# A change to a kernel

A Trainium2 kernel in Tile for eight cores. Each change is traced through the code before it is run; then its result is given, and at the end why.

## The inputs

From the reference program:

~~~python
D_MODEL = 1024
BATCH = 1
SEQ = 1024
DEPTH = 1
D_MIX = D_MODEL
POOL_WINDOWS = (2, 4, 8, 16)
POOL_GROUPS = len(POOL_WINDOWS)
POOL_CH = 64
POOL_WIDTH = POOL_GROUPS * POOL_CH
MAX_WIN = max(POOL_WINDOWS)
HGRN_WIDTH = D_MIX - POOL_WIDTH
HGRN_HEAD_DIM = 128
HGRN_HEADS = HGRN_WIDTH // HGRN_HEAD_DIM
CHUNK = 64
D_FF = 4 * D_MODEL
RMS_EPS = 1e-5
IN_WIDTH = POOL_WIDTH + 4 * HGRN_WIDTH
kernel_name = "hymba_pool_hgrn2_hybrid"
_drawn_inputs = setup_float32
def setup_float32(seed: int = 0) -> dict:
    key = jax.random.key(0)
    ks = jax.random.split(key, 12)
    f32 = jnp.float32
    x = jax.random.normal(ks[0], (BATCH, SEQ, D_MODEL), f32)
    norm_mix_g = 1.0 + 0.05 * jax.random.normal(ks[1], (DEPTH, D_MODEL), f32)
    w_in = jax.random.normal(ks[2], (DEPTH, D_MODEL, IN_WIDTH), f32) * D_MODEL ** -0.5
    pool_w = jax.random.normal(ks[3], (DEPTH, POOL_GROUPS, POOL_CH, POOL_CH), f32) * POOL_CH ** -0.5
    pool_scale = 1.0 + 0.1 * jax.random.normal(ks[4], (DEPTH, POOL_WIDTH), f32)
    hgrn_lb_logits = 0.5 * jax.random.normal(ks[5], (DEPTH, HGRN_WIDTH), f32)
    hgrn_norm_g = 1.0 + 0.05 * jax.random.normal(ks[6], (DEPTH, HGRN_WIDTH), f32)
    w_out = jax.random.normal(ks[7], (DEPTH, D_MIX, D_MODEL), f32) * D_MIX ** -0.5
    norm_mlp_g = 1.0 + 0.05 * jax.random.normal(ks[8], (DEPTH, D_MODEL), f32)
    w_up = jax.random.normal(ks[9], (DEPTH, D_MODEL, D_FF), f32) * D_MODEL ** -0.5
    w_down = jax.random.normal(ks[10], (DEPTH, D_FF, D_MODEL), f32) * D_FF ** -0.5
    final_norm_g = 1.0 + 0.05 * jax.random.normal(ks[11], (D_MODEL,), f32)
    return {"x": x, "norm_mix_g": norm_mix_g, "w_in": w_in, "pool_w": pool_w,
            "pool_scale": pool_scale, "hgrn_lb_logits": hgrn_lb_logits,
            "hgrn_norm_g": hgrn_norm_g, "w_out": w_out, "norm_mlp_g": norm_mlp_g,
            "w_up": w_up, "w_down": w_down, "final_norm_g": final_norm_g}
def setup_float32(seed=0):
    import zlib
    import numpy as np
    out = dict(_drawn_inputs(seed))
    spreads = {}
    factors = {}
    for name, (base, spread) in spreads.items():
        noise = np.random.default_rng([zlib.crc32(name.encode()), seed]).standard_normal(out[name].shape)
        drawn = base * np.exp(spread * noise) if base else spread * noise
        out[name] = __import__('jax').numpy.asarray(drawn.astype(out[name].dtype))
    for name, factor in factors.items():
        out[name] = (out[name] * factor).astype(out[name].dtype)
    return out
def setup_inputs():
    return {k: jnp.asarray(v).astype(jnp.bfloat16) for k, v in setup_float32(0).items()}
~~~

## The kernel

This version passes the check below. Lines that stand in the diff are not repeated here, as marked.

~~~python
import ml_dtypes
import numpy as np
import concourse.bass as bass
from concourse import mybir
from concourse.libnrt import (
    PhysicalAddress,
    get_dma_mask_from_physical,
    logical_to_physical_core_id,
)
BF = mybir.dt.bfloat16
F32 = mybir.dt.float32
ACT = mybir.ActivationFunctionType
OP = mybir.AluOpType
POOL_ENG = mybir.EngineType.Pool
EPS = 1e-5
def input_shard_spec():
    return {
        "x": (None, ("core_a", "core_b"), None),
        "pool_w": (None, "hbm", None, None),
        "pool_scale": (None, "hbm"),
        "hgrn_norm_g": (None, "hbm"),
        "w_up": (None, None, "hbm"),
        "w_down": (None, "hbm", None),
    }
def _level_masks():
    s = np.arange(128)[:, None]
    j = np.arange(64)[None, :]
    cols = []
    for l in range(7):
        m = 1 << l
        cols.append((s // (2 * m) == j // m) & (s % (2 * m) < m))
    return np.concatenate(cols, axis=1).astype(ml_dtypes.bfloat16)
def _core_table():
    t = np.zeros((8, 128, 32), np.float32)
    for r in range(8):
        tg, c = r // 2, r % 2
        for j in range(3):
            live = 1.0 if j < tg else 0.0
            t[r, :, j] = live
            t[r, :, 3 + j] = 1.0 - live
        t[r, :, 6] = 1.0 if tg > 0 else 0.0
        win = np.where(np.arange(128) < 64, (2, 8)[c], (4, 16)[c])
        for k, w in enumerate((2, 4, 8, 16)):
            t[r, :, 7 + k] = win >= w
        t[r, :, 11] = 1.0 / win
# ... lines 46 to 51 stand in the diff
    return PhysicalAddress.from_phys(phys), get_dma_mask_from_physical(arm.pa.phys, phys)
def _bits(mask):
    return bin(mask).count("1")
def _low_bits(mask, n):
    picked = [e for e in range(16) if mask >> e & 1][:n]
    assert len(picked) == n
    return sum(1 << e for e in picked)
def kernel(tc, ins, outs):
    nc = tc.nc
    out = outs[0]
    masks_d = nc.inline_tensor(_level_masks(), name="level_masks")
    ident_d = nc.inline_tensor(np.eye(128).astype(ml_dtypes.bfloat16), name="ident")
    table_d = nc.inline_tensor(_core_table(), name="core_table")
    with (
        tc.sbuf_pool(name="wts", bufs=1) as wp,
# ... lines 67 to 72 stand in the diff
        xt = ap.tile([128, 2, 1024], BF, name="xt")
        xv = ins["x"][0].rearrange("(t p) d -> p t d", p=128)
        for t in range(2):
            nc.sync.dma_start(out=xt[:, t], in_=xv[:, t])
        ident = wp.tile([128, 128], BF, name="ident_sb")
# ... lines 78 to 83 stand in the diff
        wv = ins["w_in"][0].rearrange("(k p) c -> p k c", p=128)
        def load_in(dst, base, width):
            nc.sync.dma_start(
                out=w_in[:, :, dst : dst + width], in_=wv[:, :, bass.ds(c_sp * width + base, width)]
# ... lines 88 to 118 stand in the diff
            out=w_out[:, 1:4],
            in_=ins["w_out"][0, bass.ds(c_sp * 384 + 256, 384), :].rearrange("(k p) n -> p k n", p=128),
# ... lines 121 to 181 stand in the diff
                nc.tensor.matmul(
# ... lines 183 to 213 stand in the diff
            for h in range(3):
                nc.tensor.matmul(
                    ps[:, h], KT[:, h * 2 + c], V[:, c, h * 128 : h * 128 + 128], start=True, stop=True
                )
# ... lines 218 to 236 stand in the diff
                peers = [(tg, *_peer(arm, tg * 2 + me % 2)) for tg in range(4)]
                for tg, pa, mask in sorted(peers, key=lambda q: _bits(q[2])):
                    mine = _low_bits(mask & ~taken, 4)
                    taken |= mine
                    sends.append(
                        bass.RemoteDMATransfer(
                            dma_engine_mask=mine,
                            srcs=[pay[:]],
                            dsts=[bass.Dst(got[:, me // 2], rid=pa.rid, pnc=pa.pnc, write_sem=s_state.sem)],
                            alu_op=bass.HOSTGEN_ALU_COPY,
# ... lines 247 to 288 stand in the diff
                for h in range(3):
                    tok = slice(c * 128, c * 128 + 128)
                    nc.tensor.matmul(ps[:, h], K0[:, h, tok], qr[:, h, tok], start=True, stop=True)
                dg = mp.tile([128, 3, 128], BF, name=f"dg{c}")
                nc.vector.tensor_tensor(
                    dg[:], ps[:], ident[:].unsqueeze(1).broadcast_to([128, 3, 128]), OP.mult
# ... lines 295 to 316 stand in the diff
            cur = uP
# ... lines 318 to 358 stand in the diff
                first = True
                for c in range(2):
                    tok = slice(c * 128, c * 128 + 128)
                    nc.tensor.matmul(
                        ps[:, tok], V[:, c, hs], Dg[c][:, h], start=first, stop=False, skip_group_check=True
                    )
                    first = False
                    for l in range(7):
                        m = 1 << l
                        dst = ps[:, tok].rearrange("p (b two m) -> p b two m", two=2, m=m)[:, :, 1]
                        nc.tensor.matmul(
                            dst, V[:, c, hs], A[h][c][:, l].rearrange("p (b m) -> p b m", m=m),
                            start=False, stop=False, skip_group_check=True,
                        )
# ... lines 373 to 429 stand in the diff
                for k in range(8):
                    nc.tensor.matmul(
                        ps[:], w_up[:, k, f * 128 : f * 128 + 128], h2T[:, k], start=(k == 0), stop=(k == 7)
                    )
# ... lines 434 to 460 stand in the diff
                        cc.wait_inc(semf, 64, acquire=[fin[t][:]])
        late.__exit__(None, None, None)
        ov = out[0].rearrange("(g t p) d -> p g t d", g=4, t=2)
        for t in range(2):
            nc.sync.dma_start(
                out=ov[:, :, t], in_=fin[t][:].rearrange("p g a b -> p g (a b)"), cond=(pid == 0)
            )
~~~

## The check

Each version is built for the chip and then run in the instruction-level simulator with its race detector on. The run must end, and the outputs must be finite and agree with the reference within bounds. A version can fail by a data race, a semaphore race, a deadlock, NaN or inf, wrong values, a read of memory that it has not written, or a refusal by the build. The simulator fills memory that was never written with NaN and refuses most reads of bytes that still belong to an earlier tile. Tile gives a tile its slot at its first write; tiles of one tag take their slots in the order in which the code first writes them, while other ready work may be reordered; a deadlock over slots is found when the kernel is built.

## Change 1, to the kernel above

~~~diff
--- before.py
+++ after.py
@@ -46,6 +46,11 @@
         for i in range(16):
             t[r, :, 16 + i] = 1.0 / (np.minimum(i + 1, win) if tg == 0 else win)
     return t
+def _gate(tc, dma, inst, why):
+    tc.add_manual_dep(
+        dma.ins, inst.ins.name,
+        mybir.DependencyInfo(mybir.DependencyClass.Sync, mybir.DependencyReason.DATA), reason=why,
+    )
 def _peer(arm, rank):
     base = arm.logical - arm.logical % 8
     phys = logical_to_physical_core_id(base + rank, arm.node_id_4, trn_type="TRN2")
@@ -67,6 +72,9 @@
         tc.sbuf_pool(name="act", bufs=1) as ap,
         tc.sbuf_pool(name="rot", bufs=2) as rp,
         tc.psum_pool(name="psum", bufs=8) as pp,
+        tc.manual_schedule(
+            engines={mybir.EngineType.PE, mybir.EngineType.Activation, mybir.EngineType.DVE, POOL_ENG}
+        ),
     ):
         def bank(shape, dt=F32, name="ps"):
             return pp.tile(shape, dt, name=name, tag="ps")
@@ -78,6 +86,7 @@
         nc.scalar.dma_start(out=ident[:], in_=ident_d[:, :])
         gmix = wp.tile([128, 8], BF, name="gmix")
         nc.scalar.dma_start(out=gmix[:], in_=ins["norm_mix_g"].rearrange("o (k p) -> p (o k)", p=128))
+        nc.scalar.preload_act_table_set("sigmoid_and_others")
         pid = nc.sync.partition_id()
         c_sp = nc.sync.snap(pid & 1)
         w_in = wp.tile([128, 8, 1664], BF, name="w_in_sb")
@@ -88,31 +97,32 @@
             )
         F_, V_, Q_, G_, P_ = 0, 384, 768, 1152, 1536
         load_in(F_, 1024, 384)
+        load_in(Q_, 256, 384)
         load_in(P_, 0, 128)
         load_in(V_, 1792, 384)
+        load_in(G_, 2560, 384)
         table = wp.tile([128, 32], F32, name="table")
         pid_pl = nc.gpsimd.partition_id()
         nc.gpsimd.dma_start(out=table[:], in_=table_d[bass.ds(pid_pl, 1), :, :].rearrange("o p f -> p (o f)"))
+        tb = table
         masks = wp.tile([128, 7, 64], BF, name="masks")
         nc.gpsimd.dma_start(out=masks[:], in_=masks_d[:, :].rearrange("p (l j) -> p l j", l=7))
         pscale = wp.tile([128, 1], BF, name="pscale")
         nc.gpsimd.dma_start(out=pscale[:], in_=ins["pool_scale"].rearrange("o p -> p o"))
-        pscale32 = wp.tile([128, 1], F32, name="pscale32")
-        nc.gpsimd.tensor_copy(pscale32[:], pscale[:])
         ghn = wp.tile([128, 3], BF, name="ghn")
         nc.gpsimd.dma_start(out=ghn[:], in_=ins["hgrn_norm_g"].rearrange("o (k p) -> p (o k)", p=128))
         gmlp = wp.tile([128, 8], BF, name="gmlp")
         nc.gpsimd.dma_start(out=gmlp[:], in_=ins["norm_mlp_g"].rearrange("o (k p) -> p (o k)", p=128))
         pw = wp.tile([128, 128], BF, name="pw")
-        nc.gpsimd.memset(pw[:], 0.0)
+        nc.vector.memset(pw[:], 0.0)
         for g in range(2):
             nc.gpsimd.dma_start(out=pw[g * 64 : g * 64 + 64, g * 64 : g * 64 + 64], in_=ins["pool_w"][0, g])
         eps = wp.tile([128, 1], F32, name="eps")
         nc.vector.memset(eps[:], EPS)
         ones = wp.tile([128, 128], BF, name="ones")
-        nc.gpsimd.memset(ones[:], 1.0)
-        load_in(Q_, 256, 384)
-        load_in(G_, 2560, 384)
+        nc.vector.memset(ones[:], 1.0)
+        c_dv = nc.vector.snap(nc.vector.partition_id())
+        halo_slot = nc.gpsimd.snap((pid_pl >> 1) + 3 & 3)
         w_out = wp.tile([128, 4, 1024], BF, name="w_out_sb")
         nc.sync.dma_start(out=w_out[:, 0], in_=ins["w_out"][0, bass.ds(c_sp * 128, 128), :])
         nc.sync.dma_start(
@@ -121,61 +131,81 @@
         )
         w_up = wp.tile([128, 8, 2048], BF, name="w_up_sb")
         uv = ins["w_up"][0].rearrange("(k p) c -> p k c", p=128)
-        for h in range(4):
-            nc.sync.dma_start(out=w_up[:, :, h * 512 : h * 512 + 512], in_=uv[:, :, h * 512 : h * 512 + 512])
         dv = ins["w_down"][0].rearrange("(k p) n -> p k n", p=128)
         w_down = [wp.tile([128, 8, 1024], BF, name="w_down_lo"), None]
-        def load_down(half):
-            for h in range(2):
-                k = half * 8 + h * 4
-                nc.sync.dma_start(out=w_down[half][:, h * 4 : h * 4 + 4], in_=dv[:, k : k + 4])
-        load_down(0)
         gfin = wp.tile([128, 1024], BF, name="gfin")
-        nc.sync.dma_start(out=gfin[:], in_=ins["final_norm_g"][:].unsqueeze(0).broadcast_to([128, 1024]))
-        def rms_rows(src, junk):
-            ss = rp.tile([128, 1], F32, name="ss")
-            nc.scalar.activation(junk if isinstance(junk, bass.AP) else junk[:], src, ACT.Square, accum_out=ss[:])
+        def load_up(h, after):
+            hs = slice(h * 512, h * 512 + 512)
+            _gate(tc, nc.sync.dma_start(out=w_up[:, :, hs], in_=uv[:, :, hs]), after, "exchange first")
+        def load_down(half, h, after):
+            k = half * 8 + h * 4
+            dma = nc.sync.dma_start(out=w_down[half][:, h * 4 : h * 4 + 4], in_=dv[:, k : k + 4])
+            _gate(tc, dma, after, "exchange first")
+        def sum_sq(src, junk, on_act, ss):
+            if on_act:
+                nc.scalar.activation(junk, src, ACT.Square, scale=1.0 / 32, accum_out=ss)
+            else:
+                nc.vector.scalar_tensor_tensor(junk, src, 1.0 / 1024, src, OP.mult, OP.mult, accum_out=ss)
+        def rstd(ss):
             rs = rp.tile([128, 1], F32, name="rs")
-            nc.scalar.activation(rs[:], ss[:], ACT.Sqrt, scale=1.0 / 1024, bias=eps[:])
-            nc.vector.reciprocal(rs[:], rs[:])
+            nc.gpsimd.tensor_scalar(rs[:], ss[:], EPS, -0.5, OP.add, OP.pow)
             return rs
-        def norm_transpose(src, t, gain, dstT):
-            hn = rp.tile([128, 1024], BF, name="hn")
-            rs = rms_rows(src, hn)
-            nc.vector.tensor_scalar(hn[:], src, rs[:], None, OP.mult)
+        def transpose_in(hn, t, gain, dstT):
             ps = bank([128, 8, 128], BF)
             for k in range(8):
                 nc.tensor.transpose(ps[:, k], hn[:, k * 128 : k * 128 + 128], ident[:])
             cols = slice(t * 128, t * 128 + 128)
+            nd = 5
             nc.vector.tensor_tensor(
-                dstT[:, :, cols], ps[:], gain[:].unsqueeze(2).broadcast_to([128, 8, 128]), OP.mult
-            )
+                dstT[:, :nd, cols], ps[:, :nd], gain[:, :nd].unsqueeze(2).broadcast_to([128, nd, 128]), OP.mult
+            )
+            for k in range(nd, 8):
+                nc.scalar.activation(dstT[:, k, cols], ps[:, k], ACT.Copy, scale=gain[:, k : k + 1])
         mix = tc.sbuf_pool(name="mix", bufs=1)
         mp = mix.__enter__()
+        gmix32 = wp.tile([128, 8], F32, name="gmix32")
+        gmlp32 = wp.tile([128, 8], F32, name="gmlp32")
+        pscale32 = wp.tile([128, 1], F32, name="pscale32")
         hT = mp.tile([128, 8, 256], BF, name="hT")
-        for t in range(2):
-            norm_transpose(xt[:, t], t, gmix, hT)
-        def proj_T(off, n=1):
-            ps = bank([128, n, 256])
-            for i in range(n):
-                for k in range(8):
-                    nc.tensor.matmul(
-                        ps[:, i], w_in[:, k, off + i * 128 : off + i * 128 + 128], hT[:, k],
-                        start=(k == 0), stop=(k == 7),
-                    )
+        hns, rss = [], []
+        for t in range(2):
+            hn = rp.tile([128, 1024], BF, name="hn")
+            ss = rp.tile([128, 1], F32, name="ss")
+            sum_sq(xt[:, t], hn[:], t == 0, ss[:])
+            hns.append(hn)
+            rss.append(rstd(ss))
+        nc.scalar.copy(gmix32[:], gmix[:])
+        for t in range(2):
+            nc.vector.tensor_scalar(hns[t][:], xt[:, t], rss[t][:], None, OP.mult)
+        for t in range(2):
+            transpose_in(hns[t], t, gmix32, hT)
+        nc.gpsimd.tensor_copy(pscale32[:], pscale[:])
+        nc.gpsimd.tensor_copy(gmlp32[:], gmlp[:])
+        def proj_T(off):
+            ps = bank([128, 256])
+            for k in range(8):
+                nc.tensor.matmul(
+                    ps[:], w_in[:, k, off : off + 128], hT[:, k], start=(k == 0), stop=(k == 7)
+                )
             return ps
         T0 = mp.tile([128, 3, 256], F32, name="T0")
         K0 = mp.tile([128, 3, 256], BF, name="K0")
         for h in range(3):
             ps = proj_T(F_ + h * 128)
-            nc.scalar.activation(T0[:, h], ps[:, 0], ACT.Sigmoid)
-            nc.scalar.activation(K0[:, h], ps[:, 0], ACT.Sigmoid, scale=-1.0)
+            nc.scalar.activation(T0[:, h], ps[:], ACT.Sigmoid)
+            nc.scalar.activation(K0[:, h], ps[:], ACT.Sigmoid, scale=-1.0)
+        qr = mp.tile([128, 3, 256], BF, name="qr")
+        Q0 = mp.tile([128, 3, 256], BF, name="Q0")
+        for h in range(3):
+            ps = proj_T(Q_ + h * 128)
+            sg = rp.tile([128, 256], BF, name="sg")
+            nc.scalar.activation(sg[:], ps[:], ACT.Sigmoid)
+            nc.vector.tensor_tensor(qr[:, h], ps[:], sg[:], OP.mult)
         pay = ap.tile([128, 404], BF, name="pay")
         uP = mp.tile([128, 16 + 256], BF, name="uP")
-        ps = proj_T(P_)
-        nc.scalar.copy(uP[:, 16:272], ps[:, 0])
-        nc.gpsimd.tensor_copy(pay[:, 388:404], uP[:, 256:272])
+        psP = proj_T(P_)
         V = mp.tile([128, 2, 384], BF, name="V")
+        psV = []
         for t in range(2):
             ps = bank([128, 384])
             for k in range(8):
@@ -183,31 +213,46 @@
                     ps[:], hT[:, k, t * 128 : t * 128 + 128], w_in[:, k, V_ : V_ + 384],
                     start=(k == 0), stop=(k == 7),
                 )
-            nc.scalar.copy(V[:, t], ps[:])
-        Ts, Ks = [T0], [K0]
+            psV.append(ps)
+        def blocks(x, m):
+            return x[:].rearrange("p h t -> p (h t)").rearrange("p (b two m) -> p b two m", two=2, m=m)
+        Ts, Ks, Qs = [T0], [K0], [Q0]
         for l in range(7):
-            m, nb = 1 << l, 768 >> (l + 1)
-            Tl = Ts[l][:].rearrange("p h t -> p (h t)").rearrange("p (b two) -> p b two", two=2)
-            src = Ks[l][:].rearrange("p h t -> p (h t)").rearrange("p (b two m) -> p b two m", two=2, m=m)
-            Kn = mp.tile([128, 3, 256], BF, name=f"K{l + 1}")
-            dst = Kn[:].rearrange("p h t -> p (h t)").rearrange("p (b two m) -> p b two m", two=2, m=m)
-            nc.vector.tensor_tensor(
-                dst[:, :, 0], src[:, :, 0], Tl[:, :, 1:2].broadcast_to([128, nb, m]), OP.mult
-            )
-            nc.scalar.copy(dst[:, :, 1], src[:, :, 1])
+            Tl = blocks(Ts[l], 1)
             Tn = mp.tile([128, 3, 256 >> (l + 1)], F32, name=f"T{l + 1}")
-            nc.vector.tensor_tensor(
-                Tn[:].rearrange("p h t -> p (h t)"), Tl[:, :, 0], Tl[:, :, 1], OP.mult
-            )
-            Ks.append(Kn)
+            nc.gpsimd.tensor_tensor(
+                Tn[:].rearrange("p h t -> p (h t)"), Tl[:, :, 0, 0], Tl[:, :, 1, 0], OP.mult
+            )
             Ts.append(Tn)
         T7 = Ts[7]
+        def climb(X, l, side, name):
+            m, nb = 1 << l, 768 >> (l + 1)
+            src, Tl = blocks(X[l], m), blocks(Ts[l], 1)
+            Xn = mp.tile([128, 3, 256], BF, name=f"{name}{l + 1}")
+            dst = blocks(Xn, m)
+            nc.scalar.copy(dst[:, :, 1 - side], src[:, :, 1 - side])
+            nc.vector.tensor_tensor(
+                dst[:, :, side], src[:, :, side], Tl[:, :, 1 - side].broadcast_to([128, nb, m]), OP.mult
+            )
+            X.append(Xn)
+        for l in range(7):
+            climb(Ks, l, 0, "K")
+            if l == 2:
+                nc.scalar.copy(uP[:, 16:272], psP[:])
+            if l == 3:
+                nc.vector.tensor_tensor(Q0[:], qr[:], T0[:], OP.mult)
+        for t in range(2):
+            nc.scalar.copy(V[:, t], psV[t][:])
+        nc.gpsimd.tensor_copy(pay[:, 388:404], uP[:, 256:272])
+        nc.gpsimd.tensor_tensor(pay[:, 384:387], T7[:, :, 0], T7[:, :, 1], OP.mult)
+        nc.gpsimd.memset(pay[:, 387:388], 0.0)
         ps = bank([128, 6, 128], BF)
         for h in range(3):
             for c in range(2):
                 nc.tensor.transpose(ps[:, h * 2 + c], Ks[7][:, h, c * 128 : c * 128 + 128], ident[:])
         KT = mp.tile([128, 6, 128], BF, name="KT")
         nc.scalar.copy(KT[:], ps[:])
+        climb(Qs, 0, 1, "Q")
         U = []
         for c in range(2):
             ps = bank([128, 3, 128])
@@ -218,19 +263,18 @@
             U.append(ps)
         U0 = mp.tile([128, 3, 128], BF, name="U0")
         nc.scalar.copy(U0[:], U[0][:])
+        climb(Qs, 1, 1, "Q")
         for h in range(3):
             nc.vector.scalar_tensor_tensor(
                 pay[:, h * 128 : h * 128 + 128], U0[:, h], T7[:, h, 1:2], U[1][:, h], OP.mult, OP.add
             )
-        nc.vector.tensor_tensor(pay[:, 384:387], T7[:, :, 0], T7[:, :, 1], OP.mult)
-        nc.gpsimd.memset(pay[:, 387:388], 0.0)
         got = ap.tile([128, 4, 404], BF, name="got")
         oth = [ap.tile([128, 1024], BF, name=f"oth{t}") for t in range(2)]
         dth = [ap.tile([128, 1024], BF, name=f"dth{t}") for t in range(2)]
         fin = [ap.tile([128, 4, 2, 512], BF, name=f"fin{t}") for t in range(2)]
         shared = [got[:], *(b[:] for b in oth), *(b[:] for b in dth), *(b[:] for b in fin)]
-        with tc.collective(replica_groups=[list(range(8))], shared_outs=shared, sems=7) as cc:
-            s_state, s_o0, s_o1, s_d0, s_d1, s_f0, s_f1 = cc.sems
+        with tc.collective(replica_groups=[list(range(8))], shared_outs=shared, sems=8) as cc:
+            s_state, s_o0, s_o1, s_d0, s_d1, s_d2, s_f0, s_f1 = cc.sems
             for arm in tc.SwitchCoreId([POOL_ENG], n=512):
                 me = arm.logical % 8
                 taken, sends = 0, []
@@ -247,42 +291,36 @@
                         )
                     )
                 cc.remote_dma_fused(sends)
+            sent = nc.gpsimd.memset(rp.tile([1, 1], F32, name="sent")[:], 0.0)
+            for h in range(4):
+                load_up(h, sent)
+            for h in range(2):
+                load_down(0, h, sent)
             cc.wait_inc(s_state, 16, acquire=[got[:]])
-            qr = mp.tile([128, 3, 256], BF, name="qr")
-            Q0 = mp.tile([128, 3, 256], BF, name="Q0")
-            for h in range(3):
-                ps = proj_T(Q_ + h * 128)
-                sg = rp.tile([128, 256], BF, name="sg")
-                nc.scalar.activation(sg[:], ps[:, 0], ACT.Sigmoid)
-                nc.vector.tensor_tensor(qr[:, h], ps[:, 0], sg[:], OP.mult)
-            nc.vector.tensor_tensor(Q0[:], qr[:], T0[:], OP.mult)
+            A = [[None, None] for _ in range(3)]
+            sc = [[bank([128, 7, 64]) for c in range(2)] for h in range(3)]
+            def scores(l):
+                m = 1 << l
+                for h in range(3):
+                    for c in range(2):
+                        tok = slice(c * 128, c * 128 + 128)
+                        rhs = Qs[l][:, h, tok].rearrange("p (b two m) -> p b two m", two=2, m=m)[:, :, 1]
+                        nc.tensor.matmul(
+                            sc[h][c][:, l].rearrange("p (b m) -> p b m", m=m), Ks[l][:, h, tok], rhs,
+                            start=True, stop=True,
+                        )
+            scores(0)
+            scores(1)
+            for l in range(2, 7):
+                climb(Qs, l, 1, "Q")
+                scores(l)
+            Q8 = mp.tile([128, 3, 128], BF, name="Q8")
             G1 = mp.tile([128, 3, 256], BF, name="G1")
             for h in range(3):
-                ps = proj_T(G_ + h * 128)
-                sg = rp.tile([128, 256], BF, name="sg")
-                nc.scalar.activation(sg[:], ps[:, 0], ACT.Sigmoid)
-                nc.vector.scalar_tensor_tensor(
-                    G1[:, h], ps[:, 0], ghn[:, h : h + 1], sg[:], OP.mult, OP.mult
-                )
-            Qs = [Q0]
-            for l in range(7):
-                m, nb = 1 << l, 768 >> (l + 1)
-                Tl = Ts[l][:].rearrange("p h t -> p (h t)").rearrange("p (b two) -> p b two", two=2)
-                src = Qs[l][:].rearrange("p h t -> p (h t)").rearrange("p (b two m) -> p b two m", two=2, m=m)
-                Qn = mp.tile([128, 3, 256], BF, name=f"Q{l + 1}")
-                dst = Qn[:].rearrange("p h t -> p (h t)").rearrange("p (b two m) -> p b two m", two=2, m=m)
-                nc.vector.tensor_tensor(
-                    dst[:, :, 1], src[:, :, 1], Tl[:, :, 0:1].broadcast_to([128, nb, m]), OP.mult
-                )
-                nc.scalar.copy(dst[:, :, 0], src[:, :, 0])
-                Qs.append(Qn)
-            Q8 = mp.tile([128, 3, 256], BF, name="Q8")
-            nc.scalar.copy(Q8[:, :, 0:128], Qs[7][:, :, 0:128])
-            for h in range(3):
-                nc.vector.tensor_scalar(
-                    Q8[:, h, 128:256], Qs[7][:, h, 128:256], T7[:, h, 0:1], None, OP.mult
-                )
-            A = [[None, None] for _ in range(3)]
+                for c in range(2):
+                    a = mp.tile([128, 7, 64], BF, name=f"A{h}{c}")
+                    nc.vector.tensor_tensor(a[:], sc[h][c][:], masks[:], OP.mult)
+                    A[h][c] = a
             Dg = []
             for c in range(2):
                 ps = bank([128, 3, 128])
@@ -295,22 +333,37 @@
                 )
                 Dg.append(dg)
             for h in range(3):
-                for c in range(2):
-                    ps = bank([128, 7, 64])
-                    tok = slice(c * 128, c * 128 + 128)
-                    for l in range(7):
-                        m = 1 << l
-                        rhs = Qs[l][:, h, tok].rearrange("p (b two m) -> p b two m", two=2, m=m)[:, :, 1]
-                        nc.tensor.matmul(
-                            ps[:, l].rearrange("p (b m) -> p b m", m=m), Ks[l][:, h, tok], rhs,
-                            start=True, stop=True,
-                        )
-                    a = mp.tile([128, 7, 64], BF, name=f"A{h}{c}")
-                    nc.vector.tensor_tensor(a[:], ps[:], masks[:], OP.mult)
-                    A[h][c] = a
-            tb = table
-            halo_slot = nc.vector.snap((nc.vector.partition_id() >> 1) + 3 & 3)
-            nc.vector.tensor_scalar(
+                ps = proj_T(G_ + h * 128)
+                sg = rp.tile([128, 256], BF, name="sg")
+                nc.scalar.activation(sg[:], ps[:], ACT.Sigmoid)
+                nc.vector.scalar_tensor_tensor(
+                    G1[:, h], ps[:], ghn[:, h : h + 1], sg[:], OP.mult, OP.mult
+                )
+            nc.scalar.preload_act_table_set("natural_log_exp_and_others")
+            nc.gpsimd.tensor_tensor(
+                Q8[:], Qs[7][:, :, 128:256], T7[:, :, 0:1].broadcast_to([128, 3, 128]), OP.mult
+            )
+            wj = mp.tile([128, 3, 3], F32, name="wj")
+            dp = mp.tile([128, 3, 3], F32, name="dp")
+            for j in (1, 2):
+                nc.gpsimd.tensor_scalar(
+                    dp[:, j], got[:, j, 384:387], tb[:, j : j + 1], tb[:, 3 + j : 4 + j], OP.mult, OP.add
+                )
+            nc.gpsimd.tensor_tensor(dp[:, 0], dp[:, 1], dp[:, 2], OP.mult)
+            nc.gpsimd.tensor_scalar(wj[:, 0], dp[:, 0], tb[:, 0:1], None, OP.mult)
+            nc.gpsimd.tensor_scalar(wj[:, 1], dp[:, 2], tb[:, 1:2], None, OP.mult)
+            nc.gpsimd.tensor_copy(wj[:, 2], tb[:, 2:3].broadcast_to([128, 3]))
+            S = mp.tile([128, 3, 384], F32, name="S")
+            Sb = mp.tile([128, 3, 128], BF, name="Sb")
+            for j in range(3):
+                nc.gpsimd.tensor_tensor(
+                    S[:, j].rearrange("p (h v) -> p h v", h=3),
+                    got[:, j, 0:384].rearrange("p (h v) -> p h v", h=3),
+                    wj[:, j].unsqueeze(2).broadcast_to([128, 3, 128]), OP.mult,
+                )
+            nc.gpsimd.tensor_tensor(S[:, 0], S[:, 0], S[:, 1], OP.add)
+            nc.gpsimd.tensor_tensor(Sb[:].rearrange("p h v -> p (h v)"), S[:, 0], S[:, 2], OP.add)
+            nc.gpsimd.tensor_scalar(
                 uP[:, 0:16], got[:, bass.ds(halo_slot, 1), 388:404].rearrange("p o f -> p (o f)"),
                 tb[:, 6:7], None, OP.mult,
             )
@@ -318,41 +371,19 @@
             for k, w in enumerate((1, 2, 4, 8)):
                 nxt = mp.tile([128, 272], F32, name=f"win{k}", tag="win", bufs=2)
                 lo = 2 * w - 1
-                nc.vector.scalar_tensor_tensor(
+                nc.gpsimd.scalar_tensor_tensor(
                     nxt[:, lo:272], cur[:, lo - w : 272 - w], tb[:, 7 + k : 8 + k], cur[:, lo:272], OP.mult, OP.add
                 )
                 cur = nxt
             pT = mp.tile([128, 256], BF, name="pT")
             edge = mp.tile([128, 16], F32, name="edge")
-            nc.vector.tensor_tensor(edge[:], cur[:, 16:32], tb[:, 16:32], OP.mult)
-            nc.vector.tensor_tensor(pT[:, 0:16], edge[:], uP[:, 16:32], OP.subtract)
-            nc.vector.scalar_tensor_tensor(
+            nc.gpsimd.tensor_tensor(edge[:], cur[:, 16:32], tb[:, 16:32], OP.mult)
+            nc.gpsimd.tensor_tensor(pT[:, 0:16], edge[:], uP[:, 16:32], OP.subtract)
+            nc.gpsimd.scalar_tensor_tensor(
                 pT[:, 16:256], cur[:, 32:272], tb[:, 11:12], uP[:, 32:272], OP.mult, OP.subtract
             )
             yT = ap.tile([128, 4, 256], BF, name="yT")
-            ps = bank([128, 256])
-            nc.tensor.matmul(ps[:], pw[:], pT[:], start=True, stop=True)
-            nc.scalar.activation(yT[:, 0], ps[:], ACT.Copy, scale=pscale32[:])
-            wj = mp.tile([128, 3, 3], F32, name="wj")
-            dp = mp.tile([128, 3, 3], F32, name="dp")
-            for j in (1, 2):
-                nc.vector.tensor_scalar(
-                    dp[:, j], got[:, j, 384:387], tb[:, j : j + 1], tb[:, 3 + j : 4 + j], OP.mult, OP.add
-                )
-            nc.vector.tensor_tensor(dp[:, 0], dp[:, 1], dp[:, 2], OP.mult)
-            nc.vector.tensor_scalar(wj[:, 0], dp[:, 0], tb[:, 0:1], None, OP.mult)
-            nc.vector.tensor_scalar(wj[:, 1], dp[:, 2], tb[:, 1:2], None, OP.mult)
-            S = mp.tile([128, 3, 128], F32, name="S")
-            Sb = mp.tile([128, 3, 128], BF, name="Sb")
-            for h in range(3):
-                hs = slice(h * 128, h * 128 + 128)
-                nc.vector.tensor_scalar(S[:, h], got[:, 0, hs], wj[:, 0, h : h + 1], None, OP.mult)
-                nc.vector.scalar_tensor_tensor(
-                    S[:, h], got[:, 1, hs], wj[:, 1, h : h + 1], S[:, h], OP.mult, OP.add
-                )
-                nc.vector.scalar_tensor_tensor(
-                    Sb[:, h], got[:, 2, hs], tb[:, 2:3], S[:, h], OP.mult, OP.add
-                )
+            po = []
             for h in range(3):
                 ps = bank([128, 256])
                 hs = slice(h * 128, h * 128 + 128)
@@ -373,57 +404,68 @@
                 nc.tensor.matmul(
                     ps[:, 128:256], U0[:, h], Qs[7][:, h, 128:256], start=False, stop=False, skip_group_check=True
                 )
-                nc.tensor.matmul(ps[:], Sb[:, h], Q8[:, h], start=False, stop=True, skip_group_check=True)
+                po.append(ps)
+            for h in range(3):
+                ps = po[h]
+                nc.tensor.matmul(
+                    ps[:, 0:128], Sb[:, h], Qs[7][:, h, 0:128], start=False, stop=False, skip_group_check=True
+                )
+                nc.tensor.matmul(ps[:, 128:256], Sb[:, h], Q8[:, h], start=False, stop=True, skip_group_check=True)
                 sq = rp.tile([128, 256], BF, name="sq")
                 nc.scalar.activation(sq[:], ps[:], ACT.Square)
                 pn = bank([128, 256])
                 nc.tensor.matmul(pn[:], ones[:], sq[:], start=True, stop=True)
                 rs = rp.tile([128, 256], F32, name="rso")
-                nc.scalar.activation(rs[:], pn[:], ACT.Sqrt, scale=1.0 / 128, bias=eps[:])
-                nc.vector.reciprocal(rs[:], rs[:])
+                nc.scalar.activation(rs[:], pn[:], ACT.Ln, scale=1.0 / 128, bias=eps[:])
+                nc.scalar.activation(rs[:], rs[:], ACT.Exp, scale=-0.5)
                 gr = rp.tile([128, 256], F32, name="gr")
                 nc.vector.tensor_tensor(gr[:], rs[:], G1[:, h], OP.mult)
                 nc.vector.tensor_tensor(yT[:, 1 + h], ps[:], gr[:], OP.mult)
+            ps = bank([128, 256])
+            nc.tensor.matmul(ps[:], pw[:], pT[:], start=True, stop=True)
+            nc.scalar.activation(yT[:, 0], ps[:], ACT.Copy, scale=pscale32[:])
             def pair_send(src, dst, sem):
                 for arm in tc.SwitchCoreId([POOL_ENG], n=512):
                     pa, mask = _peer(arm, (arm.logical % 8) ^ 1)
                     assert mask == 0xFFFF
-                    cc.remote_dma(
-                        dst[:], src[:], remote_sem=sem, pid=pa.pnc, routing_id=pa.rid, dma_engine_mask=mask
-                    )
-                cc.wait_inc(sem, 16, acquire=[dst[:]])
-            def pair_sum(psums, base, sem, dst, name):
-                part = lp.tile([128, 1024], BF, name=f"part_{name}")
-                res = base if base.dtype == F32 else ap.tile([128, 1024], F32, name=f"res_{name}")
-                for n in range(2):
-                    ns = slice(n * 512, n * 512 + 512)
-                    nc.scalar.copy(part[:, ns], psums[n][:])
-                pair_send(part, dst, sem)
-                for n in range(2):
-                    ns = slice(n * 512, n * 512 + 512)
-                    nc.vector.tensor_tensor(res[:, ns], psums[n][:], base[:, ns], OP.add)
-                nc.vector.tensor_tensor(res[:], res[:], dst[:], OP.add)
-                return res
+                    cc.remote_dma(dst, src, remote_sem=sem, pid=pa.pnc, routing_id=pa.rid, dma_engine_mask=mask)
             mix.__exit__(None, None, None)
             late = tc.sbuf_pool(name="late", bufs=1, reuse_waits="tile")
             lp = late.__enter__()
             w_down[1] = lp.tile([128, 8, 1024], BF, name="w_down_hi")
-            load_down(1)
             h2T = lp.tile([128, 8, 256], BF, name="h2T")
-            x1 = []
+            x1 = [ap.tile([128, 1024], F32, name=f"x1_{t}") for t in range(2)]
+            halves = (slice(0, 512), slice(512, 1024))
+            ops = []
             for t, sem in ((0, s_o0), (1, s_o1)):
-                psums = []
+                part = lp.tile([128, 1024], BF, name=f"part_o{t}")
+                pss = [bank([128, 512]) for n in range(2)]
                 for n in range(2):
-                    ps = bank([128, 512])
-                    for k in range(4):
+                    for k in (1, 2, 3, 0):
                         nc.tensor.matmul(
-                            ps[:], yT[:, k, t * 128 : t * 128 + 128], w_out[:, k, n * 512 : n * 512 + 512],
-                            start=(k == 0), stop=(k == 3),
+                            pss[n][:], yT[:, k, t * 128 : t * 128 + 128], w_out[:, k, halves[n]],
+                            start=(k == 1), stop=(k == 0),
                         )
-                    psums.append(ps)
-                x1.append(pair_sum(psums, xt[:, t], sem, oth[t], f"o{t}"))
-            for t in range(2):
-                norm_transpose(x1[t][:], t, gmlp, h2T)
+                    (nc.scalar.copy if n else nc.vector.tensor_copy)(part[:, halves[n]], pss[n][:])
+                pair_send(part[:], oth[t][:], sem)
+                for n in range(2):
+                    nc.vector.tensor_tensor(x1[t][:, halves[n]], pss[n][:], xt[:, t, halves[n]], OP.add)
+            sent = nc.gpsimd.memset(rp.tile([1, 1], F32, name="sent")[:], 0.0)
+            for h in range(2):
+                load_down(1, h, sent)
+            nc.sync.dma_start(out=gfin[:], in_=ins["final_norm_g"][:].unsqueeze(0).broadcast_to([128, 1024]))
+            for t, sem in ((0, s_o0), (1, s_o1)):
+                cc.wait_inc(sem, 16, acquire=[oth[t][:]])
+                hn = rp.tile([128, 1024], BF, name="hn")
+                s2 = rp.tile([128, 2], F32, name="s2")
+                for n in range(2):
+                    nc.vector.tensor_tensor(x1[t][:, halves[n]], x1[t][:, halves[n]], oth[t][:, halves[n]], OP.add)
+                    sum_sq(x1[t][:, halves[n]], hn[:, halves[n]], True, s2[:, n : n + 1])
+                ss = rp.tile([128, 1], F32, name="ss")
+                nc.gpsimd.tensor_tensor(ss[:], s2[:, 0:1], s2[:, 1:2], OP.add)
+                rs = rstd(ss)
+                nc.vector.tensor_scalar(hn[:], x1[t][:], rs[:], None, OP.mult)
+                transpose_in(hn, t, gmlp32, h2T)
             aT = lp.tile([128, 16, 256], BF, name="aT")
             for f in range(16):
                 ps = bank([128, 256])
@@ -434,27 +476,51 @@
                 r = rp.tile([128, 256], F32, name="r", bufs=4)
                 nc.scalar.activation(r[:], ps[:], ACT.Relu)
                 nc.vector.tensor_tensor(aT[:, f], r[:], r[:], OP.mult)
-            for t, sem, semf in ((0, s_d0, s_f0), (1, s_d1, s_f1)):
-                psums = []
+            c_own = nc.vector.snap((c_dv & 1) * 512)
+            sems = ((s_d0, None, s_f0), (s_d1, s_d2, s_f1))
+            for t in range(2):
+                sa, sb, semf = sems[t]
+                part = lp.tile([128, 1024], BF, name=f"part_d{t}")
+                pss = [bank([128, 512]) for n in range(2)]
                 for n in range(2):
-                    ps = bank([128, 512])
                     for k in range(16):
                         nc.tensor.matmul(
-                            ps[:], aT[:, k, t * 128 : t * 128 + 128], w_down[k // 8][:, k % 8, n * 512 : n * 512 + 512],
+                            pss[n][:], aT[:, k, t * 128 : t * 128 + 128], w_down[k // 8][:, k % 8, halves[n]],
                             start=(k == 0), stop=(k == 15),
                         )
-                    psums.append(ps)
-                x2 = pair_sum(psums, x1[t], sem, dth[t], f"d{t}")
+                    if n == 0 or t == 0:
+                        nc.scalar.copy(part[:, halves[n]], pss[n][:])
+                    else:
+                        nc.scalar.copy(part[:, 512:768], pss[n][:, 0:256])
+                        nc.vector.tensor_copy(part[:, 768:1024], pss[n][:, 256:512])
+                    if sb is not None:
+                        pair_send(part[:, halves[n]], dth[t][:, halves[n]], (sa, sb)[n])
+                    elif n == 1:
+                        pair_send(part[:], dth[t][:], sa)
+                    nc.vector.tensor_tensor(x1[t][:, halves[n]], pss[n][:], x1[t][:, halves[n]], OP.add)
+                s2 = rp.tile([128, 2], F32, name="s2")
                 y = lp.tile([128, 2, 512], BF, name=f"y{t}")
-                rs = rms_rows(x2[:], y[:].rearrange("p a b -> p (a b)"))
-                nc.vector.scalar_tensor_tensor(
-                    y[:].rearrange("p a b -> p (a b)"), x2[:], rs[:], gfin[:], OP.mult, OP.mult
-                )
+                yo = lp.tile([128, 512], BF, name=f"yo{t}")
+                x2g = lp.tile([128, 512], F32, name=f"x2g{t}")
+                if sb is None:
+                    cc.wait_inc(sa, 16, acquire=[dth[t][:]])
+                for n in range(2):
+                    if sb is not None:
+                        cc.wait_inc((sa, sb)[n], 16, acquire=[dth[t][:, halves[n]]])
+                    nc.vector.tensor_tensor(x1[t][:, halves[n]], x1[t][:, halves[n]], dth[t][:, halves[n]], OP.add)
+                    sum_sq(x1[t][:, halves[n]], y[:, n], True, s2[:, n : n + 1])
+                nc.vector.tensor_tensor(
+                    x2g[:], x1[t][:, bass.ds(c_own, 512)], gfin[:, bass.ds(c_own, 512)], OP.mult
+                )
+                ss = rp.tile([128, 1], F32, name="ss")
+                nc.gpsimd.tensor_tensor(ss[:], s2[:, 0:1], s2[:, 1:2], OP.add)
+                rs = rstd(ss)
+                nc.vector.tensor_scalar(yo[:], x2g[:], rs[:], None, OP.mult)
                 for arm in tc.SwitchCoreId([POOL_ENG], n=512):
                     me = arm.logical % 8
                     pa, mask = _peer(arm, 0)
                     cc.remote_dma(
-                        fin[t][:, me // 2, me % 2], y[:, me % 2], remote_sem=semf,
+                        fin[t][:, me // 2, me % 2], yo[:], remote_sem=semf,
                         pid=pa.pnc, routing_id=pa.rid, dma_engine_mask=_low_bits(mask, 8),
                     )
                     if me == 0:
~~~

### Trace

**Step 1. The hunks.**
- `_gate` adds a Sync edge between a DMA and a Pool instruction.
- `tc.manual_schedule` fixes the written order on PE, Activation, DVE and Pool.
- Loads: Q, G, `w_up`, `w_down` and `gfin` move; `pw` and `ones` memsets go to DVE; `c_dv` is a new register, and `halo_slot` moves to a Pool register.
- Norm: `sum_sq`, `rstd` (Pool, `OP.pow`), `transpose_in` (DVE 5 blocks, ACT 3).
- Projections take one bank each; Q goes before the exchange, G after the scores.
- `climb` replaces the K and Q loops; T products run on Pool.
- `scores` keeps six banks open over seven levels.
- State, halo and window work goes to Pool; `S` grows to [128,3,384]; `Q8` shrinks to [128,3,128].
- Output norm uses Ln and Exp.
- Pair sends are split from their waits; `s_d2` is new; `yo` and `x2g` carry the owned half.

**Step 2. PSUM slots.** Do eight slots suffice in written order? Numbering the `ps` tiles by first write: transposes 0,1; F 2–4; Q 5–7; P 8; V 9,10; K transposes 11; U 12,13; scores 14–19; Dg 20,21; G 22–24; `po` 25–27; `pn` 28–30; pool 31; out projection 32–35.
- Tile 8 needs tile 0, which DVE and ACT drain in `transpose_in`.
- At `scores(0)`, six slots are wanted beside U's two. P is drained by `nc.scalar.copy(uP[:, 16:272], psP[:])` at l==2, V by the copies after the climb, and tile 11 by the KT copy; all come before and none needs a score.
- Dg takes the slots of U, read by the `U0` copy and the `pay` operation, both written earlier.
- G takes score slots, drained by the mask products that precede Dg on DVE.
- `pn` takes Dg and G slots; `po` stays open over three slots only.

No PE instruction waits for a reader placed behind something that PE has yet to do.

**Step 3. climb and scores.** For K, side 0: `dst[:, :, 0]` = src 0 × `Tl[:, :, 1]`, half 1 copied, as before. For Q, side 1 multiplies by `Tl[:, :, 0]`, also as before. At l=0, nb=384 and m=1; l=3, nb=48 and m=8; l=6, nb=6 and m=64. `blocks(Ts[6],1)` has 12 elements, 6 pairs, matching nb, and T7 is [128,3,2].

Does `scores(l)` ever index past `Qs`? Two climbs leave Qs[0..2]; `climb(2)` then `scores(2)` reads Qs[2]; the last climb makes Qs[7]. `Q0` is written at K level 3, before `climb(Qs, 0, ...)`. Indices hold.

Each score matmul has `start=True` on its own 64 columns. The PSUM page says only bits are cleared, not data, and nothing accumulates there, so earlier levels survive.

**Step 4. Output accumulation.** The first matmul has start; every other adds or overwrites by bit. The last one is split: `Sb × Qs[7][:, h, 0:128]` and `Sb × Q8`. Previously Q8's first half was a copy of Qs[7], so the sums are equal. Columns 0:128 now never see stop=True. The PSUM page says `last_mm` has no observable effect, and `skip_group_check=True` stands on these lines.

**Step 5. State combine.** `wj[:,0]` = dp1·dp2·live0, `wj[:,1]` = dp2·live1, `wj[:,2]` = live2. Three products and two sums give the old formula. Every slot of `got` is acquired after 16. `pay` is wholly written: 0:384 by DVE, 384:387, 387 and 388:404 by Pool, all before the send.

Window bounds: lo=1,3,7,15 reads from 0,1,3,7, each the previous valid start. `uP[:,0:16]` is written on Pool first, at slot ((pid>>1)+3)&3 from a Pool register.

**Step 6. Pool operands.** Does any Pool instruction touch PSUM? T, `pay`, `Q8`, `dp`, `wj`, `S`, `Sb`, `uP`, `nxt`, `edge`, `pT`, `rs`, `ss` are all SBUF. Legality of `OP.pow` and `scalar_tensor_tensor` on Pool is not stated by the Trainium skill; this remains a small risk. Accumulator outputs are F32.

**Step 7. Norm values.** Square with scale 1/32 sums x²/1024; the DVE form multiplies by 1/1024; then (ss+EPS)^-0.5. Ln(pn/128+eps) followed by Exp with scale -0.5 is the same root. `gmix32` and `gmlp32` are written by ACT and Pool before `transpose_in`.

**Step 8. Space, in bytes.**
- `wts`: 86016 of big weights plus 2048 = 88064.
- `act`: xt 4096, pay 832, got 3232, oth and dth 8192, fin 16384, yT 2048, x1 8192 = 42976.
- `rot`: hn 4096, sg 1024, sq 1024, rso 2048, gr 2048, r 4096, small 256 = 14592.
- `mix`: hT 4096, T 6144, K and Q 24576, S 4608, A 5376, rest 14944 = 59744.

The total is 205376, against about 212992 usable: some 7 KiB remain. `late` is 47104, below `mix`.

**Step 9. Pair exchange.** Could Pool wait before sending? Its order is send o0, send o1, `sent`, wait o0, wait o1. Each send needs `part`, made by PE, ACT and DVE without the partner's data. For d0: send, then wait. For d1: send half 0 on `s_d1`, half 1 on `s_d2`, then both waits.

Core 0 waits for `s_f0` at 64 before its d1 send. Other cores' f0 sends need only d0 traffic, already sent, so no cycle. One semaphore per in-flight transfer agrees with the DMA page's warning that two transfers sharing a count can pass early. Eight senders of 8 engines give 64, unchanged.

Are source bytes overwritten during a send? `part_o0`, `part_o1`, `part_d0`, `part_d1`, `yo0`, `yo1` are distinct tiles in a bufs=1 pool; `x1` is not a send source. The second d1 half writes other columns.

**Step 10. Gated loads and rotating tiles.** The first `sent` follows the state send and needs none of the peers' data. The second follows the o sends. `w_down_hi` waits besides for `mix` readers, which precede the out projection, so nothing closes a loop. `hn`, `ss`, `rs` and `s2` need two live slots at most. PE meets `w_up` and `w_down` as ordinary tile reads, which Tile orders.

**Step 11. Final half.** `c_own` = (pid&1)·512 agrees with `fin[t][:, me // 2, me % 2]`. `x2g` is read after both halves of x1 are summed; `gfin` is loaded before. `yo` is [128,512], as is its destination. In the split copy of the last bank, ACT and DVE read one bank; Tile serialises two engines on a bank.

**Step 12. Weighing.** No certain fault was found. The riskiest new access is the six open score banks; the `uP`, V and KT copies written before `scores(0)` close it. Left over are Pool instruction legality and builder behaviour under the manual order. The forecast is a pass.

Verdict before the run: it passes the check (chance of passing: 82 in 100).

### Result

The version was refused by the build.

~~~text
AssertionError: tensor_scalar on nc.gpsimd: op0=add and op1=pow must each be one of bypass, add, subtract, mult, max, min, is_equal, is_gt, is_ge, is_le, is_lt, the Pool engine's TENSOR_SCALAR op set (neuron-cc: NCC_IXCG966 "Instruction engine check failed (Pool)"; a bit-vector op pair is a Vector-engine-only form there, NCC_IBIR766). not_equal and the bit-vector ops run on nc.vector.tensor_scalar; divide, pow, mod and abs_max on neither engine's tensor_scalar
~~~

## Trying a fix

The build refuses `nc.gpsimd.tensor_scalar(rs[:], ss[:], EPS, -0.5, OP.add, OP.pow)` in `rstd`, added by the change. `op0=add` is in the Pool engine's listed set; `op1=pow` is not. Step 6 left this legality open as a small risk. Moving the line to DVE cannot help, since the message says that pow runs on neither engine's `tensor_scalar`. All four norms that call `rstd` need (ss + EPS)^-0.5, with ss already a mean. The repair has to supply that root from legal operations. Ln with bias `eps[:]` and Exp with scale -0.5, as in the output norm, does so in the one helper. The table preloads should follow: the log and exp set first, the sigmoid set after the first norm. The other printed Pool `tensor_scalar` calls use only mult and add.

~~~diff
--- before.py
+++ after.py
@@ -87,5 +87,5 @@
         gmix = wp.tile([128, 8], BF, name="gmix")
         nc.scalar.dma_start(out=gmix[:], in_=ins["norm_mix_g"].rearrange("o (k p) -> p (o k)", p=128))
-        nc.scalar.preload_act_table_set("sigmoid_and_others")
+        nc.scalar.preload_act_table_set("natural_log_exp_and_others")
         pid = nc.sync.partition_id()
         c_sp = nc.sync.snap(pid & 1)
@@ -149,5 +149,6 @@
         def rstd(ss):
             rs = rp.tile([128, 1], F32, name="rs")
-            nc.gpsimd.tensor_scalar(rs[:], ss[:], EPS, -0.5, OP.add, OP.pow)
+            nc.scalar.activation(rs[:], ss[:], ACT.Ln, bias=eps[:])
+            nc.scalar.activation(rs[:], rs[:], ACT.Exp, scale=-0.5)
             return rs
         def transpose_in(hn, t, gain, dstT):
@@ -175,4 +176,5 @@
             hns.append(hn)
             rss.append(rstd(ss))
+        nc.scalar.preload_act_table_set("sigmoid_and_others")
         nc.scalar.copy(gmix32[:], gmix[:])
         for t in range(2):
~~~

No pow remains, and Ln with Exp gives the same root. `eps` is written before the first use, and no tile or byte is added. Activation now waits for the `ss` sums on Pool, but these need only squares and sends written earlier, so no cycle forms. The refusal stopped the build early, so a second fault may show: `scalar_tensor_tensor` on Pool, the eight semaphores, the manual order or the gated loads. That keeps the chance moderate. Chance of passing: 66 in 100.

The patched version was refused by the build.

~~~text
ValueError: I-1052: Engine Pool is invalid for TensorScalarPtr instruction. Must be DVE. A scalar_tensor_tensor runs only on the Vector engine (DVE), and the compiler refuses the program. Use nc.vector.scalar_tensor_tensor
~~~

### A second try, on top of the first

The first refusal, of `op1=pow`, is gone; a second fault of the change, hidden behind it, now shows. The message refuses a TensorScalarPtr instruction on Pool and says that `scalar_tensor_tensor` runs only on the Vector engine. The change moved two such calls from DVE to Pool: the window step into `nxt[:, lo:272]`, issued four times in its loop, and the one that writes `pT[:, 16:256]`. Both have to return to `nc.vector`, with unchanged operands. The other printed `scalar_tensor_tensor` calls already run there. The `tensor_scalar`, `tensor_tensor` and copy calls around them can stay on Pool, as the message names only the three-operand form. Splitting each call in two on Pool would also do, but would need another buffer and another operation.

~~~diff
--- before.py
+++ after.py
@@ -374,5 +374,5 @@
                 nxt = mp.tile([128, 272], F32, name=f"win{k}", tag="win", bufs=2)
                 lo = 2 * w - 1
-                nc.gpsimd.scalar_tensor_tensor(
+                nc.vector.scalar_tensor_tensor(
                     nxt[:, lo:272], cur[:, lo - w : 272 - w], tb[:, 7 + k : 8 + k], cur[:, lo:272], OP.mult, OP.add
                 )
@@ -382,5 +382,5 @@
             nc.gpsimd.tensor_tensor(edge[:], cur[:, 16:32], tb[:, 16:32], OP.mult)
             nc.gpsimd.tensor_tensor(pT[:, 0:16], edge[:], uP[:, 16:32], OP.subtract)
-            nc.gpsimd.scalar_tensor_tensor(
+            nc.vector.scalar_tensor_tensor(
                 pT[:, 16:256], cur[:, 32:272], tb[:, 11:12], uP[:, 32:272], OP.mult, OP.subtract
             )
~~~

No `scalar_tensor_tensor` is left on Pool. DVE now waits for the halo that Pool writes into `uP`, which needs only `Qs[7]`, `got` and work written earlier; `pay` is sent before that, so no cycle forms on one core or across cores. No tile is added. What remains is a further builder rule on Pool or on the manual order, or a simulator fault not yet reached. The pass is likelier than not. Chance of passing: 72 in 100.

The patched version passed the check.

The pass confirms that both refusals are gone; the patched version was not run on a chip. The patch cures the faults. It gives up the root and the window sums on Pool. "All four norms that call `rstd`" should read three: input, MLP and final. "would need another buffer" is false for the window step: `nxt` can hold its own product. No run tested the moved preloads alone, so their need is unproven.

## Why change 1 failed

Two rules of the build decide the case, both stated by its messages: each operator of a `tensor_scalar` on Pool must be in the listed set, and a `scalar_tensor_tensor` belongs to the Vector engine whatever its operators. The kernel before the change kept both: it took its roots with `ACT.Sqrt` and `nc.vector.reciprocal`, and issued its window arithmetic from `nc.vector`. The first refusal ended the build, so the second rule could show only once `rstd` was mended.

On a chip. The build refuses this version, so no program exists and nothing reaches a chip.

The trace in hindsight. Step 6 met both places and left them. It named `OP.pow` and `scalar_tensor_tensor` on Pool, called their legality "a small risk", and Step 12 forecast a pass. Both doubts were faults. The printed code could still show that the kernel before took its roots on ACT and DVE, that its printed Pool compute was copies and memsets, and that `OP.pow` was wholly new, called for every norm but the output norm, which uses Ln and Exp. Step 7 checked the value of the power and not whether the instruction exists.

Step 4's "Columns 0:128 now never see stop=True" is right, and the patched version passed with it. Step 8's sum of 205376 agrees with its own parts, but its "rest 14944" is 1536 too large: the remaining `mix` tiles, padded to 32 bytes, make 13408, so the margin is about 9,000 bytes and not some 7 KiB. Step 9's "Core 0 waits for `s_f0` at 64 before its d1 send" is false: `cc.wait_inc` as written here executes nothing and holds no engine, and it is later accesses of `fin[0]`, not the d1 send, that wait for the count. For the same reason the waits that Step 9 sets in Pool's order after the o, d0 and d1 sends are not Pool waits. Its "without the partner's data" holds for the o sends only, since `part_d0` and `part_d1` rest on `aT` and so on `oth`. Its finding of no cycle does not depend on those waits.

To carry over. When a change moves arithmetic to the Pool engine with an operator or an instruction form new to that engine in the kernel, treat its legality as an open fault, and check the form as well as `op0` and `op1` separately. For `tensor_scalar`, `pow` is refused on Pool and, by the message, on the Vector engine too; `scalar_tensor_tensor` is refused on Pool altogether. A refusal names one fault and may hide the next.
